# Two-layer mixer trunk with a dense feed-forward and a mixture of experts

A Trainium2 kernel in Tile, and a series of changes to it. Each change is traced through the code, then its result is given.

The kernel streams weights from DRAM in pieces; each piece lands in a `raw` or `hs` tile and is split by ScalarE and an elementwise engine into `whi` and `wlo`. TensorE forms the products with these weights from high and low parts in PSUM, and closures queued in `pend`, `pend2` and `tasks` evacuate, transpose and scatter the results between later matmuls. In the expert phase `moe_run` walks gate, up and down items. Position 1 is interleaved with other positions as a wide item with a second lane, `SECOND`, and `moe_rest` handles tokens beyond capacity inside conditional blocks. Tile slots and the semaphores derived from tile accesses order all engines; the tag `four` has six slots.

## The inputs

The reference program's inputs, by name, type and shape:

~~~text
x: float32 [1, 256, 1024]
meta_tokens: float32 [16, 1024]
ln_in_g: float32 [1024]
ln_in_b: float32 [1024]
w_in: float32 [2, 1024, 8192]
lower_bounds: float32 [2, 1024]
hg_norm_g: float32 [2, 1024]
w_hg_out: float32 [2, 1024, 1024]
conv_w: float32 [2, 31, 1024]
conv_b: float32 [2, 1024]
conv_ln_g: float32 [2, 1024]
conv_ln_b: float32 [2, 1024]
w_conv_out: float32 [2, 1024, 1024]
w_out: float32 [2, 1024, 1024]
ln1_g: float32 [2, 1024]
ln1_b: float32 [2, 1024]
ffn_w_gate: float32 [1, 1024, 2816]
ffn_w_up: float32 [1, 1024, 2816]
ffn_w_down: float32 [1, 2816, 1024]
moe_router: float32 [1, 1024, 8]
moe_w_gate: float32 [1, 8, 1024, 3584]
moe_w_up: float32 [1, 8, 1024, 3584]
moe_w_down: float32 [1, 8, 3584, 1024]
ln2_g: float32 [2, 1024]
ln2_b: float32 [2, 1024]
~~~

## The kernel

This version passes the check below. Parts that the changes do not touch are left out, as marked.

~~~python
from contextlib import ExitStack
import concourse.bass as bass
import concourse.tile as tile
from concourse import mybir
from concourse.masks import make_identity
F32 = mybir.dt.float32
F32R = mybir.dt.float32r
I32 = mybir.dt.int32
U8 = mybir.dt.uint8
AF = mybir.ActivationFunctionType
ALU = mybir.AluOpType
AX = mybir.AxisListType
PSUM = bass.MemoryType.PSUM
P = 128
D = 1024
KB = D // P
NM = 16
S = 256
T = NM + S
NH = 8
TAPS = 31
PADL = TAPS - 1
FF = 2816
NE = 8
FFE = 3584
ALPHA = 4.0 ** 0.25
LN_EPS = 1e-5
RMS_EPS = 1e-6
G = FFE // 512
CW, CAP, SLIM, GR = 256, 128, 64, 1024
FULL, SECOND = CAP + SLIM, "second"
RAW, SPLIT, DENSE = 6, 6, 244
AHEAD, EXTRA, END = DENSE + 6, 6, 340
PIECES = DENSE + 8 * 12 * G
MID = 3
BP = (2, 3, 3, 4)
ORD = (0, 0), (0, 1), (1, 0)
FIRST = NE - 1
ORDER = [0, 2, 3, 4, 5, 6, 7]
WIDE = [0] * 21 + [1] * 21
G23, GSL, GW = (0, 4), (2, 3), (3, 1)
LATE = 3
CUT = 768
WARM = 22, 4, 11, 14, 13
VECS = ["lower_bounds", "hg_norm_g", "conv_b", "conv_ln_g", "conv_ln_b",
        "ln1_g", "ln1_b", "ln2_g", "ln2_b"]
def f32(ap):
    return ap.bitcast(F32)
class Halves:
    def __init__(self, tiles):
        self.t = tiles
    def blk(self, b, lo=0, hi=None):
        t = self.t[b // 4]
        return t[:, b % 4, lo:t.shape[2] if hi is None else hi]
class Priced:
    def __init__(self, eng, owner):
        self.eng, self.owner = eng, owner
# ... lines 58 to 66 left out
class Tables:
    LOG, SIG, SILU = "natural_log_exp_and_others", "sigmoid_and_others", "silu_and_others"
    SETS = {AF.Exp: (LOG,), AF.Ln: (LOG,), AF.Sigmoid: (SIG,), AF.Silu: (SILU,), AF.Tanh: (SILU, SIG)}
    def __init__(self, eng):
        self.eng, self.now = eng, None
    def need(self, func):
        sets = self.SETS.get(func, (self.now,))
        if self.now not in sets:
            self.now = sets[0]
            self.eng.preload_act_table_set(self.now)
    def activation(self, out, in_, func, **k):
        self.need(func)
        return self.eng.activation(out, in_, func, **k)
class Trunk:
    def __init__(self, ctx, tc, I, out):
        self.ctx, self.tc, self.nc, self.I, self.out = ctx, tc, tc.nc, I, out
        pool = lambda name, bufs, **k: ctx.enter_context(tc.tile_pool(name=name, bufs=bufs, **k))
# ... lines 84 to 89 left out
        self.dp = tc.tile_pool(name="mixer", bufs=1)
# ... lines 91 to 99 left out
    def name(self, s="t"):
        self.n += 1
        return f"{s}{self.n}"
    def half(self, n, dt=F32, nm="hs", k=4):
        return self.hs.tile([P, k, n], dt, tag="hs", name=self.name(nm))
    def wide(self, n):
        return self.hs.tile([P, 4, n], F32, tag="wide", name=self.name("wide"), bufs=2)
    def halves(self, n, dt=F32, nm="hs"):
        return Halves([self.half(n, dt, nm), self.half(n, dt, nm)])
    def tmp(self, shape, dt=F32):
        return self.tp.tile(shape, dt, tag="tmp", name=self.name("tmp"))
    def mm(self, shape=(P, 512)):
        return self.ps.tile(list(shape), F32, tag="mm", name=self.name("mm"))
    def ca(self, shape=(P, 512)):
        return self.pc.tile(list(shape), F32, tag="ca", name=self.name("ca"))
    def st(self, shape=(P, 512)):
        return self.pst.tile(list(shape), F32, tag="st", name=self.name("st"))
    def warm(self, n):
        ps = self.ca((P, P))
        for _ in range(n):
            self.nc.tensor.matmul(ps, self.ones, self.ones, start=True, stop=True)
    def pause(self):
        self.t_dve = max(self.t_dve, self.t_pe)
    def pump(self):
# ... lines 124 to 129 left out
        self.t_dve = max(self.t_dve, self.t_pe - 6.0)
        while self.fill and self.t_dve < self.t_pe - 2.0:
            try:
                next(self.fill[0])
            except StopIteration:
                self.fill.pop(0)
    def drain(self):
        while self.stream:
            try:
                next(self.stream[0])
            except StopIteration:
                self.stream.pop(0)
    def finish_fill(self):
        while self.fill:
            try:
                next(self.fill[0])
            except StopIteration:
                self.fill.pop(0)
    def flush(self):
        pend, self.pend = self.pend, []
        for f in pend:
            f()
    def split_half(self, hi, lo, src):
        self.A.activation(hi, src, AF.Copy, scale=0.5)
        self.V.scalar_tensor_tensor(lo, src, 0.5, f32(hi), op0=ALU.mult, op1=ALU.subtract)
    def split(self, hi, lo, src, eng=None):
        self.A.activation(hi, src, AF.Copy)
        (eng or self.V).tensor_tensor(lo, src, f32(hi), op=ALU.subtract)
    def plan(self):
        I = self.I
        u = []
        def piece(w, a, b, c0):
            u.append(w[a:b, c0:c0 + CW].rearrange("(k p) n -> p k n", p=P))
        def rows(w, r0, r1, c0):
            for a in range(r0, r1, 4 * P):
                piece(w, a, min(a + 4 * P, r1), c0)
        def both(*units):
            for a in range(0, D, 4 * P):
                for w, c0 in units:
                    piece(w, a, a + 4 * P, c0)
        def layer(l):
# ... lines 171 to 177 left out
            order = pair(0) + pair(1) + qfi(0) + pair(2) + pair(3) + qfi(2) + all4("OG", "GB", "CO", "GA", "HO", "WO")
            while order:
                if order[0] in (("CG", 0), ("CO", 0)):
                    both(at(*order.pop(0)), at(*order.pop(0)))
# ... lines 182 to 198 left out
    def load_ahead(self, upto):
        while len(self.loaded) < min(upto, len(self.units)):
            src = self.units[len(self.loaded)]
            src = src() if callable(src) else src
            if self.in_hs(len(self.loaded)):
                t = self.hs.tile([P, GR], F32, tag="hs", name=self.name("raw"))
            else:
                t = self.rawp.tile([P, GR], F32, tag="raw", name=self.name("raw"))
# ... lines 207 to 210 left out
    def prep(self, upto, late=None):
        while len(self.ready) < min(upto, len(self.units)):
            i = len(self.ready)
            n, room = i, {False: RAW, True: EXTRA}
            room[self.in_hs(i)] += 1
            while room[self.in_hs(n)]:
                room[self.in_hs(n)] -= 1
                n += 1
# ... lines 219 to 221 left out
            hi = self.wp.tile([P, GR], F32R, tag="whi", name=self.name("whi"))
            lo = self.wp.tile([P, GR], F32R, tag="wlo", name=self.name("wlo"))
# ... lines 224 to 228 left out
                    c = slice(a, a + step)
                    self.split(hi[:, c], lo[:, c], t[:, c], eng)
            else:
                self.A.activation(hi[:, :m], t[:, :m], AF.Copy)
                late.append(lambda a=(lo[:, :m], t[:, :m], f32(hi[:, :m])), eng=eng: eng.tensor_tensor(*a, op=ALU.subtract))
            self.ready.append([a[:, :m].rearrange("p (k n) -> p k n", k=k) for a in (hi, lo)])
    def urgent(self, i):
        return i in (0, 1) or i == PIECES - 1
    def in_hs(self, i):
        return AHEAD <= i < END and (i - AHEAD) % (RAW + EXTRA) < EXTRA
    def lo_pool(self, i):
        if i >= DENSE:
            return DENSE + 4 <= i < DENSE + 6
        return i != 1 and i < 93 or 156 <= i < DENSE - 8
    def take(self, n):
        i = self.used
        self.used += n
        self.prep(self.used)
        return [(hi[:, k, :], lo[:, k, :]) for hi, lo in self.ready[i:i + n] for k in range(hi.shape[1])]
    def gemm(self, x, lo, n, evac, psums=None, start=True, stop=True, kmap=None, kouter=False, before=None):
        nc = self.nc
        w = self.take(2)
        k = len(w)
        kmap = kmap or list(range(k))
        ps = psums or [self.mm((P, n)) for _ in range(2)]
        its = [(i, c) for i in range(k) for c in range(2)] if kouter else [(i, c) for c in range(2) for i in range(k)]
        for j, (i, c) in enumerate(its):
            if before and c == 0:
                before(i)
            xh, xl = x[0].blk(kmap[i], lo, lo + n), x[1].blk(kmap[i], lo, lo + n)
            a = slice(c * P, (c + 1) * P)
            first, last = start and i == 0, stop and i == k - 1
            nc.tensor.matmul(ps[c], w[i][0][:, a], xh, start=first, stop=False)
            nc.tensor.matmul(ps[c], w[i][0][:, a], xl, start=False, stop=False)
# ... lines 263 to 266 left out
            if j % k == k - 1:
                self.prep(self.used + SPLIT - (3 if j < k else 2))
                self.pump()
            if evac and i == k - 1:
                self.pend.append(lambda c=c: evac(c, ps[c]))
        return ps
    def gemm_both(self, x, n, evacs, other, before=None):
        nc = self.nc
        ps = [[f((P, n)) for _ in range(2)] for f in (self.mm, other)]
        for i in range(KB):
# ... lines 277 to 281 left out
            for part, y in ORD:
                for u in range(2):
                    for c in range(2):
                        first, last = i == 0 and (part, y) == ORD[0], i == KB - 1 and (part, y) == ORD[2]
                        nc.tensor.matmul(ps[u][c], w[u][i % 4][part][:, c * P:(c + 1) * P], (xh, xl)[y], start=first, stop=last)
            self.t_pe += 12 * n * 0.00041
# ... lines 288 to 295 left out
    def consts(self):
        nc, cp, I = self.nc, self.cp, self.I
        self.ident = cp.tile([P, P], F32, name="ident")
        make_identity(nc, self.ident)
        self.ones = cp.tile([P, P], F32, name="ones")
        nc.vector.memset(self.ones, 1.0 / D)
        self.eps = cp.tile([P, 2], F32, name="eps")
# ... lines 303 to 315 left out
    def level_masks(self):
        nc, cp, x = self.nc, self.cp, self.bits
        self.bits = None
        self.masks = {h: self.mix.tile([P, P], U8, name=f"mask{h}") for h in (0, 1, 2, 4, 8, 16)}
# ... lines 320 to 327 left out
    def params(self):
# ... lines 329 to 332 left out
        raw = self.hs.tile([P, 5, P], F32, tag="hs", name="params")
# ... lines 334 to 351 left out
        self.cols = cp.tile([P, P], F32, name="cols")
        self.cw = [self.mix.tile([P, TAPS, KB], F32, name=f"cw{l}") for l in range(2)]
# ... lines 354 to 364 left out
    def col(self, nm, b, l=0):
        i = self.colix[nm] + l * KB + b
        return self.cols[:, i:i + 1]
    def lower_bound(self):
# ... lines 369 to 373 left out
        c = cp.tile([P, 2, 8], F32, name="lbc")
# ... lines 375 to 388 left out
    def rstd_col(self, mv, k):
        nc = self.nc
        r = self.sp.tile([P, 1], F32, tag="rs", name=self.name("rs"), bufs=3)
# ... lines 392 to 394 left out
    def tok_mean(self, t, k, between=None):
        nc = self.nc
        st = self.sp.tile([P, 2, 6], F32, tag="bst", name=self.name("bst"))
        for c in range(2):
            nc.vector.bn_stats(st[:k, c, :], t[:k, c * 512:(c + 1) * 512])
            if between and c == 0:
                between()
        mv = self.sp.tile([P, 2], F32, tag="bmv", name=self.name("bmv"), bufs=3)
        nc.vector.bn_aggr(mv[:k], st[:k].rearrange("p c s -> p (c s)"))
        return mv
    def load_tokens(self):
# ... lines 406 to 408 left out
        for a, k in ((256, 16), (0, 128), (128, 128)):
            t = self.hs.tile([P, D], F32, tag="hs", name=self.name("xt"))
# ... lines 411 to 416 left out
    def input_norm(self, first):
# ... lines 418 to 423 left out
        nm = self.sp.tile([P, 1], F32, tag="nm", name=self.name("nm"))
# ... lines 425 to 452 left out
    def norm_sums(self, s, r, first, eng=None):
# ... lines 454 to 458 left out
        else:
            q = self.tmp(list(r.shape))
            self.A.activation(q, r, AF.Square)
            eng = eng or self.V
            eng.tensor_tensor(s1, s1, r, op=ALU.add)
            eng.tensor_tensor(s2, s2, q, op=ALU.add)
    def new_sums(self, n):
        t = self.tp.tile([P, 2, n], F32, tag="sums", name=self.name("sums"), bufs=1)
        return t[:, 0, :], t[:, 1, :]
    def rstd(self, mu, e2, n):
# ... lines 469 to 472 left out
        rs = self.tp.tile([P, n], F32, tag="rstd", name=self.name("rstd"), bufs=1)
# ... lines 474 to 482 left out
    def post_norm(self, r, s, g, b):
# ... lines 484 to 495 left out
        rs = self.tp.tile([P, T], F32, tag="rstd", name=self.name("rstd"), bufs=1)
        ahead = 4
        def shift(i):
            self.V.tensor_tensor(r.blk(i), r.blk(i), mu, op=ALU.subtract)
# ... lines 500 to 508 left out
        for i in range(KB):
# ... lines 510 to 520 left out
            if i + ahead < KB:
                shift(i + ahead)
            if low and (i % 2 or i + ahead < KB):
                low.pop()()
        return hi, lo
    def residual(self, r, h, i):
        self.A.activation(r.blk(i), f32(h[0].blk(i)), AF.Copy, scale=ALPHA)
        self.V.scalar_tensor_tensor(r.blk(i), f32(h[1].blk(i)), ALPHA, r.blk(i), op0=ALU.mult, op1=ALU.add)
    def add_to(self, r, ps, b, s):
        x = r.blk(b)
        self.V.tensor_tensor(x, x, ps, op=ALU.add)
        if b < KB - 1:
            self.norm_sums(s, x, b == 0)
    def conv(self, l, u, ready, s, t0, n, out):
        nc = self.nc
        cw = self.cw[l]
        for j in range(4):
            while j not in ready:
                self.pause()
                yield
# ... lines 541 to 596 left out
        def turn_tail():
            pt = self.ca((P, P))[:4 * NM]
            nc.tensor.transpose(pt, self.tail.rearrange("p a t -> p (a t)"), self.ident)
            self.A.activation(self.vt[:, j // 2, :], pt, AF.Copy)
        self.pend.append(turn)
    def attention(self, hf, f, k, q):
        nc, V = self.nc, self.V
        H = slice(4 * hf, 4 * hf + 4)
        a0, a1, a2 = self.att0[:, H, :], self.att1[:, H, :], self.att2[:, hf]
        banks = {}
        kt = self.sp.tile([P, 4, NM], F32, tag="kt", name=self.name("kt"))
        nc.gpsimd.tensor_copy(kt, k[:, :, S:T])
        def runs(x, w, h, r):
            return x[:, :, w].rearrange("p a (m r h) -> p a m r h", r=2, h=h)[:, :, :, r, :]
# ... lines 611 to 661 left out
        def products_128():
            p = banks[P] = self.ca((P, 4, P))
            for i in range(4):
                nc.tensor.matmul(p[:, i, :], k[:, i, :P], q[:, i, P:S], start=True, stop=True)
            self.t_pe += 0.9
# ... lines 667 to 672 left out
        def keep_256():
            p = banks.pop(S)
            self.A.activation(a0[:, :, S:T], p[:, 0], AF.Copy)
            self.A.activation(a1[:, :, P:P + NM], p[:, 1], AF.Copy)
        hs = (1, 2, 4, 8, 16, 32, 64)
        even, odd = [lambda x, r=r: x.rearrange("p a (m r) -> p a m r", r=2)[:, :, :, r] for r in range(2)]
        def times(x, y):
            V.tensor_tensor(x, x, y, op=ALU.mult)
        def pairs():
            times(odd(f), even(f))
            times(q, f)
# ... lines 684 to 690 left out
        for b in range(m + 1):
            if b < m and steps[b][0]:
                steps[b][0]()
            if b:
# ... lines 695 to 731 left out
    def mixer(self, l, h, before=None, residual=None):
# ... lines 733 to 735 left out
        self.t_pe = self.t_dve = 0.0
        u = Halves([self.wide(T + PADL) for _ in range(2)])
        for t in u.t:
            nc.gpsimd.memset(t[:, :, :PADL], 0.0)
# ... lines 740 to 744 left out
        def gate(i, ps, j):
            sg[j, i] = self.tmp([P, T])
            self.A.activation(sg[j, i], ps, AF.Tanh, scale=0.5)
        def value(i, ps, j):
            V.scalar_tensor_tensor(u.blk(2 * j + i, PADL, T + PADL), sg.pop((j, i)), 1.0, ps, op0=ALU.add, op1=ALU.mult)
            if i:
                ready.add(j)
        def to(dst, func, **kw):
            return lambda i, ps, j: self.A.activation(dst.blk(2 * j + i), ps, func, **kw)
# ... lines 754 to 764 left out
            def qe(i, ps, j):
                self.A.activation(q.blk(2 * j + i, t0), ps, AF.Silu)
# ... lines 767 to 789 left out
        def conv_out(i, ps, j):
            b = 2 * j + i
            V.scalar_tensor_tensor(m.blk(b), m.blk(b), 1.0, ps, op0=ALU.add, op1=ALU.mult)
# ... lines 793 to 820 left out
    def out_proj0(self, h, mx):
        r, s = Halves([self.wide(T) for _ in range(2)]), self.new_sums(T)
        for j in range(4):
            for i in range(2):
# ... lines 825 to 828 left out
    def ffn(self, h):
# ... lines 830 to 832 left out
        gl = [self.half(T, F32R, "f_lo") for _ in range((nb + 3) // 4)]
        hid = Halves(gh), Halves(gl)
        gs = {}
        def gate(i, ps, j):
            gs[j, i] = self.tmp([P, T])
            self.A.activation(gs[j, i], ps, AF.Silu)
        def up(i, ps, j):
            f = self.tmp([P, T])
            b = 2 * j + i
            V.tensor_tensor(f, gs.pop((j, i)), ps, op=ALU.mult)
            self.split(hid[0].blk(b), hid[1].blk(b), f)
        for j in range(FF // CW):
            evacs = [lambda i, ps, f=f, j=j: f(i, ps, j) for f in (gate, up)]
# ... lines 846 to 850 left out
        self.flush()
        r, s = Halves([self.wide(T) for _ in range(2)]), self.new_sums(T)
        for c in range(4):
            ps = None
            for i in range(2):
                self.residual(r, h, 2 * c + i)
            for a, b in ((0, 8), (8, 16), (16, 22)):
                ps = self.gemm(hid, 0, T, (lambda i, ps, c=c: self.add_to(r, ps, 2 * c + i, s)) if b == 22 else None, psums=ps,
                               start=a == 0, stop=b == 22, kmap=list(range(a, b)), kouter=c == 0)
        self.flush()
        return self.post_norm(r, s, "ln2_g", "ln2_b")
    def bcast_rows(self, *names):
        nc = self.nc
        self.gb = {}
        for nm in names:
            t = self.four(F32)
            nc.gpsimd.dma_start(t, self.I[nm][1:2, :].to_broadcast([P, D]))
            self.gb[nm] = t
    def spread_rows(self, *names):
# ... lines 870 to 872 left out
        for i, nm in enumerate(names):
            self.gb[nm] = self.four(F32)
            nc.sync.dma_start(rows[2 * i:2 * i + 2], self.I[nm][1].rearrange("(c n) -> c n", c=2))
        def part(r, dst):
            ps = self.ca((P, 512))
            one = self.ident[:2 * len(names), r:r + 1].to_broadcast([2 * len(names), P])
            nc.tensor.matmul(ps, one, rows, start=True, stop=True)
            self.pend.append(lambda: self.A.activation(dst, ps, AF.Copy))
        self.tasks += [lambda r=2 * i + c, dst=self.gb[nm][:, c * 512:(c + 1) * 512]: part(r, dst)
                       for i, nm in enumerate(names) for c in range(2)]
    def router_weights(self):
        nc, cp = self.nc, self.cp
        self.rw = cp.tile([P, 2, KB, NE], F32, name="rw")
# ... lines 886 to 888 left out
        part = cp.tile([P, 2, NE], F32, name="rwp")
        for i in range(2):
            self.V.tensor_reduce(part[:, i], self.rw[:, i].rearrange("p k e -> p e k"), axis=AX.X, op=ALU.add)
        self.rsum = cp.tile([P, 2, NE], F32, name="rws")
        def total():
            ps = self.ca((P, 2, NE))
            nc.tensor.matmul(ps, self.ones, part, start=True, stop=True)
            self.A.activation(self.rsum, ps, AF.Copy, scale=float(D))
        return total
    def residual_tok(self, h, res):
        nc = self.nc
        res += [self.hs.tile([P, D], F32, tag="wide", name=self.name("res"), bufs=2) for _ in range(2)]
# ... lines 901 to 909 left out
    def out_proj1(self, mx, res):
        nc = self.nc
        st = self.cp.tile([P, 2, 4, 6], F32, name="st1")
        lt = [self.st((P, NE)) for _ in range(2)]
        self.logit = self.cp.tile([P, 2, NE], F32, name="logit")
# ... lines 915 to 922 left out
            def f():
                for i in range(2):
                    k = 2 * j + i
                    for tt in range(2):
                        nc.tensor.matmul(lt[tt], t[:, i, tt * P:(tt + 1) * P], self.rw[:, 0, k, :], start=k == 0, stop=k == KB - 1)
# ... lines 928 to 956 left out
        mv, rs = self.cp.tile([P, 2, 2], F32, name="mv1"), self.cp.tile([P, 2], F32, name="rs1")
# ... lines 958 to 962 left out
        nm = self.cp.tile([P, 2], F32, name="nm1")
# ... lines 964 to 967 left out
        def centre(tt, c):
            v.scalar_tensor_tensor(res[tt][:, c], res[tt][:, c], mv[:, tt, 0:1], g[:, c], op0=ALU.subtract, op1=ALU.mult)
        def scale(tt, c):
            v.scalar_tensor_tensor(res[tt][:, c], res[tt][:, c], rs[:, tt:tt + 1], b[:, c], op0=ALU.mult, op1=ALU.add)
# ... lines 972 to 985 left out
    def moe_consts(self):
        nc, cp, I = self.nc, self.cp, self.I
        self.iota = cp.tile([P, 2 * P], F32, name="iota")
        nc.gpsimd.iota(self.iota, pattern=[[1, 2 * P]], base=0, channel_multiplier=0, allow_small_or_imprecise_dtypes=True)
        self.fold = cp.tile([P, SLIM], F32, name="fold")
        for i in range(2):
            nc.vector.tensor_copy(self.fold[i * SLIM:(i + 1) * SLIM], self.ident[i * SLIM:(i + 1) * SLIM, i * SLIM:(i + 1) * SLIM])
        self.count_all, self.count_before = [cp.tile([P, P], F32R, name=nm) for nm in ("count_all", "count_before")]
        t = self.tmp([P, P])
# ... lines 995 to 999 left out
        self.tie = cp.tile([P, NE, NE], F32, name="tie")
# ... lines 1001 to 1003 left out
        self.rt = cp.tile([P, KB, NE], F32, name="rt")
# ... lines 1005 to 1016 left out
    def route(self):
        nc, cp = self.nc, self.cp
        v = nc.vector
        small = lambda nm, sh, dt=F32: cp.tile(sh, dt, name=nm)
# ... lines 1021 to 1045 left out
        def ranks():
            v.tensor_copy(cnt, nt)
            v.tensor_copy(by, cnt)
            v.memset(by[:, :, FIRST:FIRST + 1], 2.0 * S)
            self.rank(er, by)
        def experts():
            v.tensor_tensor(at, er.to_broadcast([P, NE, NE]), self.iota[:, :NE, None].to_broadcast([P, NE, NE]), op=ALU.is_equal)
            sorted_by_count(ei[:, 0:1], self.iota[:, None, :NE])
            sorted_by_count(ei[:, 1:2], cnt)
            v.tensor_copy(n, ei)
# ... lines 1056 to 1059 left out
    def overflow(self, count):
        v = self.nc.vector
        t = self.tmp([P, 4])
        self.over = self.cp.tile([P, 1], I32, name="over")
        for j, (p, cap) in enumerate(((0, CAP), (1, FULL), (2, CAP), (4, SLIM))):
            v.tensor_scalar(t[:, j:j + 1], count[:, p:p + 1], -float(cap), 0.0, op0=ALU.add, op1=ALU.max)
        v.tensor_tensor(t[:, 0:2], t[:, 0:2], t[:, 2:4], op=ALU.add)
        v.tensor_tensor(self.over, t[:, 0:1], t[:, 1:2], op=ALU.add)
    def gates(self, lg, sel, sorted_by_count):
        nc, v = self.nc, self.nc.vector
        small = lambda nm, sh: self.cp.tile(sh, F32, name=nm)
# ... lines 1071 to 1084 left out
    def expert_of(self, p):
        if p == 0:
            return FIRST
        if p not in self.expert:
            self.expert[p] = self.nc.values_load(self.index[0:1, p:p + 1], engines=[mybir.EngineType.SP],
                                                 min_val=0, max_val=NE - 1)
        return self.expert[p]
    def moe_units(self, seq):
        I = self.I
        def piece(kind, p, g, h):
            e = self.expert_of(p)
            e = bass.ds(e, 1) if p else slice(e, e + 1)
            if kind == "d":
                r = (4 * g + h) * P
                src = I["moe_w_down"][0, e, r:r + P, :]
            else:
                src = I["moe_w_gate" if kind == "g" else "moe_w_up"][0, e, 2 * h * P:(2 * h + 2) * P, g * 512:(g + 1) * 512]
            return src.rearrange("e (k p) n -> p (e k) n", p=P)
        return [lambda a=(kind, p, g, h): piece(*a) for kind, p, g in seq for h in range(4)]
    @staticmethod
    def moe_seq(positions, wide=(), last=None):
        extra = [(kind, 1, g) for g in range(G) for kind in "gud"]
        wide = list(wide)
        seq = []
        for p in positions:
            for g in range(G):
                seq += [("g", p, g), ("u", p, g)]
                if g and (p != last or g < G - LATE):
                    seq.append(("d", p, g - 1))
                for _ in range(wide.pop(0) if wide else 0):
                    seq.append(extra.pop(0))
            seq += [("d", p, g) for g in range(G - 1 if p != last else G - LATE - 1, G)]
        return seq
    def one_hot(self, ps, key, width):
        n = len(ps)
        oh = self.mp.tile([P, 2, n, width], F32R, tag="oh", name=self.name("oh"), bufs=3)
        parts = [(0, FULL, 0), (FULL, width, CAP)] if width > CAP else [(0, width, 0)]
        for tt in range(2):
            for a, b, c in parts:
# ... lines 1124 to 1127 left out
    def gather_slim(self, ps, key, now=False):
# ... lines 1129 to 1132 left out
        def slice_(k):
            def f():
                if k % per == 0:
                    xs[k // per] = self.hs.tile([P, per, n, P], F32R, tag="hs", name=self.name("xg"))
                oh = box["oh"]
                pt = self.ca((P, n, 2, SLIM))
                for part in range(2):
                    for tt in range(2):
                        nc.tensor.matmul(pt[:, :, part, :], self.parts[part][tt][:, k * P:(k + 1) * P],
                                         oh[:, tt], start=tt == 0, stop=tt == 1)
                dst = xs[k // per][:, k % per].rearrange("p n (a s) -> p n a s", a=2)
                def evac():
                    box["left"] -= 1
                    if k % 2:
                        self.A.activation(dst, pt, AF.Copy)
                    else:
                        nc.vector.tensor_copy(dst, pt)
                self.pend.append(evac)
                if now:
                    self.flush()
            return f
        for i, p in enumerate(ps):
            self.x[p] = [lambda k, i=i: xs[k // per][:, k % per, i, :], box, i]
        todo = [lambda: box.update(oh=self.one_hot(ps, key, SLIM))] + [slice_(k) for k in range(KB)]
        if now:
            for f in todo:
# ... lines 1159 to 1161 left out
    def gather(self, ps, key, width, now=False, first=None):
# ... lines 1163 to 1166 left out
        def tiles():
            box["oh"] = self.one_hot(ps, key, width)
            for p in ps:
                for part in range(2):
                    for j in range(KB // per):
                        xs[p, part, j] = self.hs.tile([P, per, width], F32R, tag="hs", name=self.name("xg"))
# ... lines 1173 to 1175 left out
            def f():
                src, oh = self.parts[part], box["oh"]
                pt = self.ca((P, 2, len(ps), width))
                for i in range(2):
                    k = 2 * kk + i
                    for tt in range(2):
                        nc.tensor.matmul(pt[:, i], src[tt][:, k * P:(k + 1) * P], oh[:, tt], start=tt == 0, stop=tt == 1)
                def evac():
                    box["left"] -= 1
                    for i, p in enumerate(ps):
                        dst = xs[p, part, 2 * kk // per][:, 2 * kk % per:2 * kk % per + 2, :]
                        if part:
                            self.A.activation(dst, pt[:, :, i], AF.Copy)
                        else:
                            nc.vector.tensor_copy(dst, pt[:, :, i])
                self.pend.append(evac)
                if now:
                    self.flush()
# ... lines 1194 to 1202 left out
    def gather_lanes(self, p, key):
        nc = self.nc
        xs, box = {}, {"left": KB}
        def tiles():
            box["oh"] = self.one_hot([p], key, 2 * CAP)
            for part in (0, 1, SECOND):
                xs[part] = self.hs.tile([P, KB, P], F32R, tag="hs", name=self.name("xg"))
        def slice_(kk, part):
            def f():
                src, oh = self.parts[part], box["oh"]
                pt = self.ca((P, 2, 2 * CAP))
                for i in range(2):
                    k = 2 * kk + i
                    for tt in range(2):
                        nc.tensor.matmul(pt[:, i], src[tt][:, k * P:(k + 1) * P], oh[:, tt, 0], start=tt == 0, stop=tt == 1)
                def evac():
                    box["left"] -= 1
                    b = slice(2 * kk, 2 * kk + 2)
                    a = slice(part * SLIM, (part + 1) * SLIM)
                    for dst, v in ((xs[part][:, b], pt[:, :, :CAP]), (xs[SECOND][:, b, a], pt[:, :, CAP:FULL])):
                        if part:
                            self.A.activation(dst, v, AF.Copy)
                        else:
                            nc.vector.tensor_copy(dst, v)
                self.pend.append(evac)
            return f
        self.x[p] = [[lambda k, part=part: xs[part][:, k, :] for part in range(2)], box, 0]
        self.x[SECOND] = [lambda k: xs[SECOND][:, k, :], box, 0]
        self.tasks += [tiles] + [slice_(kk, part) for part in range(2) for kk in range(4)]
    def moe_item(self, kind, p, g, wide, slim):
        nc = self.nc
        lanes = [(p, False), (SECOND, True)] if wide else [(p, slim)]
        if kind == "d" and wide:
            self.y[p] = [[self.ca((P, 512)) for _ in range(2)], [self.mm((P, 512)) for _ in range(2)]]
        elif kind == "d" and g == 0:
            self.y[p] = [[self.st((P, 512)) for _ in range(2)]]
        while kind == "d" and any((q, g) not in self.hid for q, _ in lanes):
            self.flush()
            self.second()
        if kind != "d":
            banks = [self.mm((P, 512)) for _ in lanes]
        else:
            hid = [self.hid.pop((q, g)) for q, _ in lanes]
        near = kind == "d" and p != NE - 1 and g == G - 2 and not wide
        for h in range(4):
            (whi, wlo), *more = self.take(1)
            if kind == "d":
                first, last = h == 0 and (wide or g == 0), h == 3 and (wide or g == G - 1)
                for c in range(2):
                    cc = slice(c * 512, (c + 1) * 512)
                    high, low = [], []
                    for (_, thin), y, f in zip(lanes, self.y[p], hid):
                        high += [(y[c], f[:, h])] if thin else [(y[c], f[0][:, h]), (y[c], f[1][:, h])]
                        low += [(y[c], f[:, h] if thin else f[0][:, h])]
                    self.products(high, low, whi[:, cc], wlo[:, cc], first, last)
            else:
                for i, (whi, wlo) in enumerate([(whi, wlo), *more]):
                    high, low = [], []
                    for (q, thin), d in zip(lanes, banks):
                        x, k = self.x[q][0], 2 * h + i
                        high += [(d, x(k))] if thin else [(d, x[0](k)), (d, x[1](k))]
                        low += [(d, x(k) if thin else x[0](k))]
                    self.products(high, low, whi, wlo, h == 0 and i == 0, h == 3 and i == 1)
            if h in ((0, 2) if near else (1,)):
                self.flush()
            if near and h == 1:
                self.second()
            self.prep(self.used + SPLIT - 1)
        if kind == "d":
            if wide:
                self.pend.append(lambda: self.gain(p, g, self.y[p]))
            elif g == G - 1:
                self.pend.append(lambda: self.finish(p))
            return
        for (q, thin), d in zip(lanes, banks):
            if thin:
                self.pend.append(lambda q=q, d=d: self.fold_parts(kind, q, g, d))
            elif kind == "g":
                self.pend.append(lambda q=q, d=d: self.silu(q, g, d))
            else:
                self.pend.append(lambda q=q, d=d: self.times(q, g, d))
    def products(self, high, low, whi, wlo, first, last):
        seen = []
        for d, x in high:
            self.nc.tensor.matmul(d, x, whi, start=first and not any(d is e for e in seen), stop=False)
            seen.append(d)
        for d, x in low:
            self.nc.tensor.matmul(d, x, wlo, start=False, stop=last)
    def gain(self, p, g, ys):
        if g == 0:
            self.sum = [self.four(F32) for _ in ys]
        for s, y in zip(self.sum, ys):
            for c in range(2):
                w = s[:, c * 512:(c + 1) * 512]
                if g == 0:
                    self.A.activation(w, y[c], AF.Copy)
                else:
                    self.nc.vector.tensor_tensor(w, w, y[c], op=ALU.add)
        if g == G - 1:
            self.y[p] = [[s[:, c * 512:(c + 1) * 512] for c in range(2)] for s in self.sum]
            self.finish(p)
    def silu(self, p, g, bank):
        t = self.lane_tmp(p)
        self.A.activation(t, bank, AF.Silu)
        self.sg[p] = t
    def lane_tmp(self, p):
        if p == SECOND:
            t, self.shared = self.shared, None
            return t[:, 512:]
        if not (p == 1 and self.lanes):
            return self.tmp([P, 512])
        self.shared = self.four(F32)
        return self.shared[:, :512]
    def four(self, dt):
        return self.mp.tile([P, D], dt, tag="four", name=self.name("four"), bufs=6)
    def times(self, p, g, bank):
        nc = self.nc
        f = self.lane_tmp(p)
        nc.vector.tensor_tensor(f, self.sg[p], bank, op=ALU.mult)
        fs = self.hs.tile([P, 2, 4, P], F32R, tag="hs", name=self.name("fs"))
        fh, fl = fs[:, 0], fs[:, 1]
        def turn():
            pt = self.ca((P, 4, P))
            for i in range(4):
                nc.tensor.transpose(pt[:, i, :], f[:, i * P:(i + 1) * P], self.ident)
            def split():
                self.split(fh, fl, pt)
                self.hid[p, g] = fh, fl
            self.pend.append(split)
        self.pend2.append(turn)
    def fold_parts(self, kind, p, g, bank):
        nc = self.nc
        t = self.lane_tmp(p)
        self.A.activation(t, bank, AF.Copy)
        if kind == "g":
            self.sg[p] = t
            return
        s = self.sg[p]
        def turn():
            pt = self.ca((P, 2, 4, SLIM))
            for j, x in enumerate((s, t)):
                for i in range(4):
                    nc.tensor.matmul(pt[:, j, i, :], x[:, i * P:(i + 1) * P], self.fold, start=True, stop=True)
            def act():
                a, f = self.tmp([P, 4, SLIM]), self.tmp([P, 4, SLIM])
                fs = self.hs.tile([P, 4, P], F32R, tag="hs", name=self.name("fs")) if p == SECOND else self.tmp([P, 4, P], F32R)
                self.A.activation(a, pt[:, 0], AF.Silu)
                nc.vector.tensor_tensor(f, a, pt[:, 1], op=ALU.mult)
                self.split(fs[:, :, :SLIM], fs[:, :, SLIM:], f)
                self.hid[p, g] = fs
            self.pend.append(act)
        self.pend2.append(turn)
    def turned(self, oh, i, m, keep=False):
        x = f32(oh[:, :, i])
        box = []
        if oh.shape[3] == SLIM:
            t = self.tmp([P, 2, 2, SLIM])
            self.nc.vector.tensor_copy(t, x[:, :, None, :].to_broadcast([P, 2, 2, SLIM]))
            x = t.rearrange("p t a s -> p t (a s)")
        def turn():
            box.append(self.four(F32R)[:, :m * 2 * P].rearrange("p (m t s) -> p m t s", m=m, t=2) if keep else
                       self.tmp([P, m, 2, P], F32R))
            pt = self.ca((P, m, 2, P))
# ... lines 1366 to 1370 left out
    def turn_ahead(self, p):
        _, box, i = self.x[p]
        self.ot[p], turn = self.turned(box["oh"], i, 1, True)
        self.tasks.append(turn)
    def finish(self, p):
        nc = self.nc
        ys = self.y.pop(p)
        _, box, i = self.x[p]
        oh = box["oh"]
        width = oh.shape[3]
        parts = []
        for y in ys:
            yh, yl = [self.hs.tile([P, D], F32R, tag="hs", name=self.name("ys")) if self.y_hs or len(ys) == 2 else self.four(F32R)
                      for _ in range(2)]
            for c in range(2):
                w = slice(c * 512, (c + 1) * 512)
                self.split(yh[:, w], yl[:, w], y[c])
            parts.append((yh, yl))
        m = len(ys)
        if p in self.ot:
            ot, todo = self.ot.pop(p), []
        else:
            ot, turn = self.turned(oh, i, m)
            todo = [turn]
        def back(tt, c):
            def f():
                w = slice(c * 512, (c + 1) * 512)
                z = self.ca((P, 512))
                k = 0
                for j in range(m):
                    for part in parts[j]:
                        nc.tensor.matmul(z, ot[0][:, j, tt, :], part[:, w], start=k == 0, stop=k == 2 * m - 1)
                        k += 1
                a = self.acc[tt][:, w]
                self.pend.append(lambda: nc.vector.scalar_tensor_tensor(a, z, self.gate[:, tt, p:p + 1], a,
                                                                        op0=ALU.mult, op1=ALU.add))
            return f
        work = todo + [back(tt, c) for tt in range(2) for c in range(2)]
        self.tasks = self.tasks + work if p == 1 else work + self.tasks
    def second(self):
        late, self.pend2 = self.pend2, []
        for f in late:
            f()
    def moe_run(self, seq, start, ahead=0, wide=(), slim=()):
        self.lanes = bool(wide)
        for n, (kind, p, g) in enumerate(seq):
            if kind == "g" and (p, g) in start:
                start[p, g]()
            while self.x[p][1]["left"]:
                if self.pend:
                    self.flush()
                else:
                    self.tasks.pop(0)()
            self.moe_item(kind, p, g, p in wide, p in slim)
            self.second()
            for i in range(4 if n < ahead else 1):
                if self.tasks:
                    if i:
                        self.flush()
                    self.tasks.pop(0)()
                    if n < ahead:
                        self.flush()
        while self.pend or self.pend2 or self.tasks:
            self.flush()
            self.second()
            if self.tasks:
                self.tasks.pop(0)()
    def moe(self, ht):
        nc = self.nc
        self.x, self.y, self.hid, self.sg, self.tasks, self.pend2, self.acc = {}, {}, {}, {}, [], [], ht
        late = []
        self.prep(self.used + SPLIT, late)
# ... lines 1443 to 1445 left out
        hh, hl = [[self.hs.tile([P, D], F32R, tag="hs", name=self.name("hp")) for _ in range(2)] for _ in range(2)]
# ... lines 1447 to 1459 left out
        self.parts = hh, hl
        self.gather([0], key, CAP, True, rest)
        self.tasks += [lambda tt=tt: self.A.activation(ht[tt], ht[tt], AF.Copy, scale=ALPHA) for tt in range(2)]
        self.ot, self.y_hs = {}, False
        self.units += self.moe_units(seq[21:])
        self.tasks += self.late
        self.moe_run(seq, {G23: lambda: self.gather([2, 3], self.key, CAP),
                           GSL: lambda: self.gather_slim(slim, self.key),
                           GW: lambda: self.gather_lanes(1, self.key),
                           (7, 1): lambda: self.spread_rows("ln2_g", "ln2_b"),
                           (7, 4): lambda: self.turn_ahead(7)}, 2, [1], slim)
        self.A.need(AF.Ln)
        self.last_stats(ht)
    def moe_rest(self, ht):
        nc = self.nc
        self.sum, self.sg, self.x, self.y = None, {}, {}, {}
        over = nc.values_load(self.over[0:1, 0:1], min_val=0, max_val=S)
        with self.tc.If(over > 0):
            key2 = self.cp.tile([P, 2, NE], F32, name="key2")
            for ps, cap in (((0,), CAP), ((1,), FULL), ((2, 3), CAP), ((4, 5, 6, 7), SLIM)):
                nc.vector.tensor_scalar(key2, self.key, -float(cap), None, op0=ALU.add)
                with ExitStack() as inner:
                    for p in ps:
                        self.y_hs = p not in (0, 2)
                        n = nc.values_load(self.count[0:1, p:p + 1], min_val=0, max_val=S)
                        inner.enter_context(self.tc.If(n > cap))
                        seq = self.moe_seq([p])
                        self.units += self.moe_units(seq)
                        if cap >= CAP:
                            self.gather([p], key2, CAP, now=True)
                            self.moe_run(seq, {})
                        else:
                            self.gather_slim([p], key2, now=True)
                            self.moe_run(seq, {}, slim=[p])
            self.A.need(AF.Ln)
            self.last_stats(ht)
        with self.tc.manual_schedule():
            self.last_norm(ht)
    def last_stats(self, r):
        for tt in range(2):
            for c in range(2):
                self.nc.vector.bn_stats(self.stats[:, tt, c], r[tt][:, c * 512:(c + 1) * 512])
# ... lines 1502 to 1532 left out
    def run(self):
        nc, cp = self.nc, self.cp
        dp = self.mix = self.dp.__enter__()
        self.v = dp.tile([P, 2, NH, P], F32, name="v")
        self.vt = dp.tile([4 * NM, 2, P], F32, name="vt")
        self.att0 = dp.tile([P, NH, T], F32, name="att0")
        self.att1 = dp.tile([P, NH, P + NM], F32, name="att1")
        self.att2 = dp.tile([4 * NM, 2, 4, NM], F32, name="att2")
        self.vals = [dp.tile([P, S], F32, name=f"vals{i}") for i in range(2)]
        self.tail = dp.tile([P, 4, NM], F32, name="tail")
# ... lines 1543 to 1556 left out
            def before(i):
                if i + 2 <= KB:
                    block(i + 2)
# ... lines 1560 to 1567 left out
        self.mp = self.ctx.enter_context(self.tc.tile_pool(name="moe", bufs=2))
# ... lines 1569 to 1573 left out
def trunk(tc, I, out):
    with ExitStack() as ctx:
        Trunk(ctx, tc, I, out).run()
_INS = ["x", "meta_tokens", "ln_in_g", "ln_in_b", "w_in", "lower_bounds", "hg_norm_g", "w_hg_out", "conv_w", "conv_b",
        "conv_ln_g", "conv_ln_b", "w_conv_out", "w_out", "ln1_g", "ln1_b", "ffn_w_gate", "ffn_w_up", "ffn_w_down",
        "moe_router", "moe_w_gate", "moe_w_up", "moe_w_down", "ln2_g", "ln2_b"]
def kernel(**inputs):
# ... lines 1581 to 1585 left out
    for name in _INS:
        a = np.ascontiguousarray(inputs[name])
        arrays[f"in_{name}_dram"] = a
        aps[name] = nc.dram_tensor(f"in_{name}_dram", a.shape, mybir.dt.from_np(a.dtype), kind="ExternalInput").ap()
    out = nc.dram_tensor("out_0_dram", (1, S, D), F32, kind="ExternalOutput").ap()
# ... lines 1591 to 1595 left out
~~~

## The check

Each version is built for the chip and then run in the instruction-level simulator with its race detector on. The run must end, and the outputs must be finite and agree with the reference within bounds. A version can fail by a data race (a PSUM bank conflict among them), a semaphore race, a deadlock, NaN or inf, wrong values, a read of memory that it has not written, or a refusal by the build. The simulator fills memory that was never written with NaN and refuses most reads of bytes that still belong to an earlier tile. Tile gives a tile its slot at its first write; tiles of one tag take their slots in the order in which the code first writes them, while other ready work may be reordered; a deadlock over slots is found when the kernel is built.

## Change 1, to the kernel above

~~~diff
--- before.py
+++ after.py
@@ -238,7 +238,7 @@
         return AHEAD <= i < END and (i - AHEAD) % (RAW + EXTRA) < EXTRA
     def lo_pool(self, i):
         if i >= DENSE:
-            return DENSE + 4 <= i < DENSE + 6
+            return DENSE + 4 <= i < DENSE + 6 or i % 4 == 1 and i < PIECES - 4
         return i != 1 and i < 93 or 156 <= i < DENSE - 8
     def take(self, n):
         i = self.used
@@ -1302,22 +1302,16 @@
             self.y[p] = [[s[:, c * 512:(c + 1) * 512] for c in range(2)] for s in self.sum]
             self.finish(p)
     def silu(self, p, g, bank):
-        t = self.lane_tmp(p)
+        t = self.half_four() if p == 1 else self.tmp([P, 512])
         self.A.activation(t, bank, AF.Silu)
         self.sg[p] = t
-    def lane_tmp(self, p):
-        if p == SECOND:
-            t, self.shared = self.shared, None
-            return t[:, 512:]
-        if not (p == 1 and self.lanes):
-            return self.tmp([P, 512])
-        self.shared = self.four(F32)
-        return self.shared[:, :512]
+    def half_four(self):
+        return self.four(F32)[:, :512]
     def four(self, dt):
         return self.mp.tile([P, D], dt, tag="four", name=self.name("four"), bufs=6)
     def times(self, p, g, bank):
         nc = self.nc
-        f = self.lane_tmp(p)
+        f = self.half_four() if p == 1 else self.tmp([P, 512])
         nc.vector.tensor_tensor(f, self.sg[p], bank, op=ALU.mult)
         fs = self.hs.tile([P, 2, 4, P], F32R, tag="hs", name=self.name("fs"))
         fh, fl = fs[:, 0], fs[:, 1]
@@ -1332,7 +1326,7 @@
         self.pend2.append(turn)
     def fold_parts(self, kind, p, g, bank):
         nc = self.nc
-        t = self.lane_tmp(p)
+        t = self.half_four() if p == SECOND else self.tmp([P, 512])
         self.A.activation(t, bank, AF.Copy)
         if kind == "g":
             self.sg[p] = t
@@ -1412,7 +1406,6 @@
         for f in late:
             f()
     def moe_run(self, seq, start, ahead=0, wide=(), slim=()):
-        self.lanes = bool(wide)
         for n, (kind, p, g) in enumerate(seq):
             if kind == "g" and (p, g) in start:
                 start[p, g]()
@@ -1480,7 +1473,7 @@
                 nc.vector.tensor_scalar(key2, self.key, -float(cap), None, op0=ALU.add)
                 with ExitStack() as inner:
                     for p in ps:
-                        self.y_hs = p not in (0, 2)
+                        self.y_hs = p > 2
                         n = nc.values_load(self.count[0:1, p:p + 1], min_val=0, max_val=S)
                         inner.enter_context(self.tc.If(n > cap))
                         seq = self.moe_seq([p])
~~~

The change moves more expert-weight `wlo` subtractions to the Pool engine, replaces the tile that position 1 and `SECOND` shared with a separate `half_four` tile each, and sets `y_hs` to `p > 2` in `moe_rest`. Two things are to be checked: whether the six `four` slots cover the wide run's `half_four` tiles beside `self.sum`, and whether they cover position 1's `half_four` and `finish` tiles in `moe_rest`.

By `ORDER`, `WIDE` and `moe_seq`, each group of positions 4, 5 and 6 is followed by one item of position 1. Position 4's last group is followed by `("g", 1, 2)`, and then `("d", 4, 6)` comes; position 5's first group takes `("u", 1, 2)`. `self.sum` holds two `four` tiles from the first `gain` until `finish(1)`. The flush in `("d", 4, 6)` writes `sg[1]` and `sg[SECOND]`, two more. The flush in `("g", 5, 0)` runs `finish(4)`, whose `yh` and `yl` take slots five and six.

The flush in `("g", 5, 1)` runs `times`, whose `f` is a seventh tile. Two of four `back` tasks are issued by then. The next `second()` transposes `f` into `pt`, a `ca` tile, before the third `back` writes its `ca` tile `z`. Of the six held tiles, `self.sum` stays, `sg[1]` is read by the instruction that writes `f`, and `sg[SECOND]` is read by a `turn` whose `ca` tile comes after `pt`. So `f` waits for `yh` and `yl`, they wait for `z`, `z` follows `pt`, and `pt` needs `f`.

In `moe_rest`, position 1 adds fourteen `half_four` tiles and a `yh`, `yl` pair while `spread_rows` holds two slots. That second fault lies later; the wide run stops first.

Verdict: it deadlocks.

Result: the version deadlocked.

~~~text
DeadlockException: Deadlock detected!
Tile four2930_15979 (needed by I-15980, InstTensorTensor from kernel.py::1315) is waiting for a slot of tag 'four' of pool 'moe' (bufs=6); all of that tag's slots are held by four2620_14868, four2621_14869, four2865_15753, four2866_15755, four2880_15798, four2881_15799.
Tile raw2936_15992 (needed by I-15993, InstDMACopy from kernel.py::209) is waiting for a slot of tag 'raw' of pool 'raw' (bufs=6); all of that tag's slots are held by raw2905_15874, raw2911_15895, raw2915_15914, raw2918_15930, raw2921_15946, raw2927_15969.
If the tiles on a line above must be live at the same time, raise bufs= for their tag or give some of them another tag.
  line 1584, in kernel: with tile.TileContext(nc) as tc:
~~~

## Change 2, to the kernel above

~~~diff
--- before.py
+++ after.py
@@ -238,7 +238,7 @@
         return AHEAD <= i < END and (i - AHEAD) % (RAW + EXTRA) < EXTRA
     def lo_pool(self, i):
         if i >= DENSE:
-            return DENSE + 4 <= i < DENSE + 6
+            return DENSE + 4 <= i < DENSE + 6 or i % 4 == 1 and i < PIECES - 4
         return i != 1 and i < 93 or 156 <= i < DENSE - 8
     def take(self, n):
         i = self.used
~~~

The change widens `lo_pool`, so that every fourth expert piece below `PIECES - 4` has its `wlo` subtraction selected for the other engine. Two things are to be checked: whether every operand of the moved subtractions lies in memory which that engine can access, and whether each `wlo` tile is completely written before `products` reads it, with the slots of `raw`, `whi` and `wlo` still released in order.

`split` gives `eng` three operands, `lo`, `src` and `f32(hi)`, and the deferred closure in `prep` carries the same three. `hi` and `lo` are the `whi` and `wlo` tiles that `products` passes to `nc.tensor.matmul` as inputs; `src` receives weights from DRAM. The Trainium skill's page "PSUM — Partial Sum Buffer" states that TensorE cannot read PSUM and that DMA and GpSimd cannot touch it. All three operands therefore lie in SBUF, which GpSimd reads and writes.

`PIECES` is 244 + 8 * 12 * 7 = 916, so the new term selects 245, 249, up to 909: 167 indices, one in four. Overflow pieces start at 916 and stay as they were. Each subtraction still covers the same columns of its own `wlo`, and that write orders the matmul that reads it, whichever engine makes it.

A moved subtraction waits for its own weight load, into a `raw` or an `hs` tile, its own ScalarE copy, and a `wlo` slot freed by an earlier piece's products. None of these depends on a later piece, and the order in which the code writes the tiles of each tag is unchanged, so the move closes no circle over slots.

Verdict: it passes the check.

Result: the version passed the check.

## Change 3, on top of change 2

~~~diff
--- before.py
+++ after.py
@@ -1306,13 +1306,9 @@
         self.A.activation(t, bank, AF.Silu)
         self.sg[p] = t
     def lane_tmp(self, p):
-        if p == SECOND:
-            t, self.shared = self.shared, None
-            return t[:, 512:]
-        if not (p == 1 and self.lanes):
-            return self.tmp([P, 512])
-        self.shared = self.four(F32)
-        return self.shared[:, :512]
+        if p == 1:
+            self.shared = self.four(F32)
+        return self.tmp([P, 512]) if p not in (1, SECOND) else self.shared[:, :512] if p == 1 else self.shared[:, 512:]
     def four(self, dt):
         return self.mp.tile([P, D], dt, tag="four", name=self.name("four"), bufs=6)
     def times(self, p, g, bank):
@@ -1412,7 +1408,6 @@
         for f in late:
             f()
     def moe_run(self, seq, start, ahead=0, wide=(), slim=()):
-        self.lanes = bool(wide)
         for n, (kind, p, g) in enumerate(seq):
             if kind == "g" and (p, g) in start:
                 start[p, g]()
@@ -1480,7 +1475,7 @@
                 nc.vector.tensor_scalar(key2, self.key, -float(cap), None, op0=ALU.add)
                 with ExitStack() as inner:
                     for p in ps:
-                        self.y_hs = p not in (0, 2)
+                        self.y_hs = p > 2
                         n = nc.values_load(self.count[0:1, p:p + 1], min_val=0, max_val=S)
                         inner.enter_context(self.tc.If(n > cap))
                         seq = self.moe_seq([p])
~~~

The change makes `lane_tmp` give position 1 a `four` tile in every run, keeps `self.shared` set after `SECOND` takes its half, removes `self.lanes`, and sets `y_hs` to `p > 2` in `moe_rest`. Two things are to be checked: whether `SECOND` always receives the tile of its own item, and whether the six `four` slots cover position 1's lane tiles and its `yh` and `yl` in `moe_rest`.

For a wide item `lanes` is `(p, False)` followed by `(SECOND, True)`, and `moe_item` appends their closures in that order. `flush` calls them in order, so `silu` or `times` sets `self.shared` and the next call, `fold_parts`, takes `[:, 512:]` of that tile. The next position 1 call replaces the attribute before `SECOND` reads it again, so each item has its own tile.

In `moe_rest`, position 1 now draws a `four` tile in every `silu` and `times`, 2 * 7 = 14. `y_hs` is false for positions 0, 1 and 2, so `finish` adds three pairs. The body of `with self.tc.If(over > 0):` thus uses all six slots, and it is scheduled as one unit, so they must be free before it starts.

`spread_rows` at `(7, 1)` put `ln2_g` and `ln2_b` into two `four` tiles for the closing norm, leaving four slots. The block waits for those two; they wait for `self.last_norm(ht)`; that call reads the `ht` which the block updates. The block cannot start.

Verdict: it deadlocks.

Result: the version deadlocked.

~~~text
DeadlockException: Deadlock detected!
Tile four4385_21223 (needed by I-20043, BassTileConditionalBlock from kernel.py::1472) is waiting for a slot of tag 'four' of pool 'moe' (bufs=6); only 2 of that tag's slots are held (by four3794_19069, four3795_19071), but this control-flow block can't start until as many are free as its body uses.
If the tiles on a line above must be live at the same time, raise bufs= for their tag or give some of them another tag.
  line 1586, in kernel: with tile.TileContext(nc) as tc:
~~~

## Change 4, on top of change 2

~~~diff
--- before.py
+++ after.py
@@ -1306,13 +1306,9 @@
         self.A.activation(t, bank, AF.Silu)
         self.sg[p] = t
     def lane_tmp(self, p):
-        if p == SECOND:
-            t, self.shared = self.shared, None
-            return t[:, 512:]
-        if not (p == 1 and self.lanes):
-            return self.tmp([P, 512])
-        self.shared = self.four(F32)
-        return self.shared[:, :512]
+        if p == 1:
+            self.shared = self.four(F32)
+        return self.tmp([P, 512]) if p not in (1, SECOND) else self.shared[:, :512] if p == 1 else self.shared[:, 512:]
     def four(self, dt):
         return self.mp.tile([P, D], dt, tag="four", name=self.name("four"), bufs=6)
     def times(self, p, g, bank):
@@ -1480,7 +1476,7 @@
                 nc.vector.tensor_scalar(key2, self.key, -float(cap), None, op0=ALU.add)
                 with ExitStack() as inner:
                     for p in ps:
-                        self.y_hs = p not in (0, 2)
+                        self.y_hs = p > 2
                         n = nc.values_load(self.count[0:1, p:p + 1], min_val=0, max_val=S)
                         inner.enter_context(self.tc.If(n > cap))
                         seq = self.moe_seq([p])
~~~

The change has `lane_tmp` choose by position alone, so position 1 always draws from `four`, and sets `y_hs` to `p > 2` in `moe_rest`, while `moe_run` still assigns `self.lanes`. Two things are to be checked: whether position 1's `four` tiles in `moe_rest` can all get slots in first-write order, and whether each `self.shared[:, 512:]` belongs to the position 1 call of the same item.

`lane_tmp` tests only `p`, and no printed line reads `self.lanes` any more. In `moe_rest` the run of position 1 therefore draws one `four` tile in each `silu` and each `times`, fourteen over seven groups. With `y_hs` false for positions 0, 1 and 2, `finish` takes `yh` and `yl` from `four` three times, six more. Twenty tiles pass through the tag, so the body of `with self.tc.If(over > 0):` uses all six slots.

That block is scheduled as a unit and starts only with its slots free. Two are occupied: `spread_rows("ln2_g", "ln2_b")` filled `self.gb` for the closing norm, and `self.last_norm(ht)` comes after the block. Six are needed and four are free. The two are released by `last_norm`, which needs `ht` as the block leaves it, so the block and `last_norm` wait for each other.

In the wide run, `pend` holds position 1's closure directly before `SECOND`'s, and `flush` calls them in turn, so each upper half is of the same item. The conditional block stays closed.

Verdict: it deadlocks.

Result: the version deadlocked.

~~~text
DeadlockException: Deadlock detected!
Tile four4385_21223 (needed by I-20043, BassTileConditionalBlock from kernel.py::1473) is waiting for a slot of tag 'four' of pool 'moe' (bufs=6); only 2 of that tag's slots are held (by four3794_19069, four3795_19071), but this control-flow block can't start until as many are free as its body uses.
If the tiles on a line above must be live at the same time, raise bufs= for their tag or give some of them another tag.
  line 1587, in kernel: with tile.TileContext(nc) as tc:
~~~

## Change 5, on top of change 2

~~~diff
--- before.py
+++ after.py
@@ -1307,8 +1307,7 @@
         self.sg[p] = t
     def lane_tmp(self, p):
         if p == SECOND:
-            t, self.shared = self.shared, None
-            return t[:, 512:]
+            return self.shared[:, 512:]
         if not (p == 1 and self.lanes):
             return self.tmp([P, 512])
         self.shared = self.four(F32)
@@ -1480,7 +1479,7 @@
                 nc.vector.tensor_scalar(key2, self.key, -float(cap), None, op0=ALU.add)
                 with ExitStack() as inner:
                     for p in ps:
-                        self.y_hs = p not in (0, 2)
+                        self.y_hs = p > 2
                         n = nc.values_load(self.count[0:1, p:p + 1], min_val=0, max_val=S)
                         inner.enter_context(self.tc.If(n > cap))
                         seq = self.moe_seq([p])
~~~

The change lets `lane_tmp` return `SECOND`'s half without clearing `self.shared`, and sets `y_hs` to `p > 2` in `moe_rest`, so position 1's `yh` and `yl` there come from `four`. Two things are to be checked: whether each `SECOND` call follows the position 1 call that set its `self.shared`, and whether `finish` can get two `four` slots at position 1 in `moe_rest` beside the tiles still live.

In a wide item the closure for position 1 stands in `pend` directly before the one for `SECOND`, and `flush` calls the list in order. `silu` or `times` assigns `self.shared`; the `fold_parts` call that follows takes `[:, 512:]` of it. Clearing the attribute guarded nothing in that order, and this place holds.

In `moe_rest`, `moe_run` sets `self.lanes` to `bool(())`, so position 1's lane tiles come from `tmp`. The `four` tiles there come from `finish`. `p > 2` is false for 0, 1 and 2, so position 1 joins the others: three pairs of `yh` and `yl`, six tiles on a tag of six slots.

All three positions sit inside `with self.tc.If(over > 0):`, one scheduling unit whose slots must be free when it starts. `spread_rows` left `ln2_g` and `ln2_b` in two `four` tiles for the closing norm, so four are free. The two that are held are released in `self.last_norm(ht)`, after the block, and that call reads the `ht` the block accumulates into. The block waits for `last_norm`, and `last_norm` waits for the block.

Verdict: it deadlocks.

Result: the version deadlocked.

~~~text
DeadlockException: Deadlock detected!
Tile four4385_21223 (needed by I-20043, BassTileConditionalBlock from kernel.py::1476) is waiting for a slot of tag 'four' of pool 'moe' (bufs=6); only 2 of that tag's slots are held (by four3794_19069, four3795_19071), but this control-flow block can't start until as many are free as its body uses.
If the tiles on a line above must be live at the same time, raise bufs= for their tag or give some of them another tag.
  line 1590, in kernel: with tile.TileContext(nc) as tc:
~~~
